# A change to a kernel

A Trainium2 kernel in raw Bass. Each change is traced through the code before it is run; then its result is given, and at the end why.

## The inputs

From the reference program:

~~~python
D_MODEL = 1024
BATCH = 1
SEQ = 512
DEPTH = 2
N_AB_LAYERS = (DEPTH + 1) // 2
N_C_LAYERS = DEPTH // 2
M_HEADS = 4
M_QK_DIM = 64
M_V_DIM = 128
M_CHUNK = 64
GATE_SOFTCAP = 15.0
G_HEADS = 4
G_K_DIM = 128
G_V_DIM = 128
G_CHUNK = 64
SHORT_CONV = 4
C_HEADS = 8
C_K_DIM = D_MODEL // C_HEADS
C_V_DIM = D_MODEL // C_HEADS
C_CHUNK = 32
D_FF = 2816
FFN_CONV = 3
EPS = 1e-6
M_QK = M_HEADS * M_QK_DIM
M_V = M_HEADS * M_V_DIM
G_QK = G_HEADS * G_K_DIM
G_V = G_HEADS * G_V_DIM
AB_SPLITS = (M_QK, M_QK, M_V, M_V, M_HEADS, M_HEADS, G_QK, G_QK, G_V, G_V, G_HEADS, G_HEADS)
AB_SPLIT_IDX = tuple(int(s) for s in np.cumsum(AB_SPLITS)[:-1])
AB_IN = sum(AB_SPLITS)
AB_MIX = M_V + G_V
C_K_TOTAL = C_HEADS * C_K_DIM
C_MIX = C_HEADS * C_V_DIM
C_IN = 2 * C_K_TOTAL + 2 * C_MIX
DEPTH_2 = 1
CHUNK = 64
HEAD_DIM = 64
POOL_WINDOWS = (2, 4, 8, 16)
POOL_WIDTH = D_MODEL // 4
POOL_GROUP = POOL_WIDTH // len(POOL_WINDOWS)
DSA_WIDTH = 3 * D_MODEL // 8
FOX_WIDTH = 3 * D_MODEL // 8
def setup_inputs(seed=0):
    out = dict(first_inputs(seed))
    for name, value in second_inputs(seed + 1).items():
        if name != "x":
            out[name + "_2"] = value
    return out
def setup_inputs(seed=0):
    import zlib
    import numpy as np
    out = dict(_drawn_inputs(seed))
    spreads = {}
    factors = {'norm_g_2': 8.0, 'pool_scale_2': 4.994, 'fox_bf_2': 3.394, 'final_g_2': 2.8}
    for name, (base, spread) in spreads.items():
        noise = np.random.default_rng([zlib.crc32(name.encode()), seed]).standard_normal(out[name].shape)
        drawn = base * np.exp(spread * noise) if base else spread * noise
        out[name] = __import__('jax').numpy.asarray(drawn.astype(out[name].dtype))
    for name, factor in factors.items():
        out[name] = (out[name] * factor).astype(out[name].dtype)
    return out
~~~

## The kernel

This version passes the check below. Parts that the changes do not touch are left out, as marked.

~~~python
from contextlib import ExitStack
import numpy as np
import concourse.bass as bass
from concourse import mybir
from concourse.alu_op_type import AluOpType as ALU
F32 = mybir.dt.float32
F32R = mybir.dt.float32r
U32 = mybir.dt.uint32
ACT = mybir.ActivationFunctionType
AX = mybir.AxisListType.X
P = 128
T = 512
NT = T // P
D = 1024
KD = D // P
FF = 2816
KF = FF // P
# ... lines 18 to 24 stand in the diff
for _n, _w in _CST:
    CST[_n] = (_at, _w)
# ... lines 27 to 30 left out
COL = {}
# ... lines 32 to 41 left out
        self.eng, self.sem, self.base, self.n = eng, sem, 0, 0
    def link(self, ins):
        self.n += 1
        ins.then_inc(self.sem, 1)
        self.eng.wait_ge(self.sem, self.base + self.n)
# ... lines 47 to 49 left out
        before, per_step = self.enter
# ... lines 51 to 57 left out
class Core:
    def __init__(self, nc, a):
        self.nc, self.a, self.sems, self.old = nc, a, [], []
        sb = nc.alloc_sbuf_tensor
# ... lines 62 to 83 left out
    def sb(self, name, shape, dtype=F32):
        return self.stack.enter_context(self.nc.sbuf_tensor(name, shape, dtype))
    def sem(self, name):
        self.sems.append(self.nc.alloc_semaphore(name))
        return self.sems[-1]
# ... lines 89 to 137 left out
    def turn(self, out, x):
        for c in range(NT):
            s = slice(c * P, (c + 1) * P)
            ins = self.nc.tensor.transpose(out[:, s], x[:, s], self.c("ident"))
        return ins
# ... lines 143 to 152 left out
    def c(self, name, lo=0, hi=None):
        at, w = CST[name]
        return self.cst[:, at + lo:at + (w if hi is None else hi)]
    def p(self, name, i, n=1):
        at, _ = COL[name]
        return self.col[:, bass.ds(at + i, n)]
class Opening:
# ... lines 160 to 163 left out
        sem = k.nc.alloc_semaphore if later else k.sem
# ... lines 165 to 184 left out
    def root(self, act):
# ... lines 186 to 188 left out
        k.nc.scalar.activation(k.rn[:, :], k.rn[:, :], ACT.Exp, scale=-0.5).then_inc(self.rooted, 1)
# ... lines 190 to 203 left out
    def sum(self, pe):
        k = self.k
        pe.wait_ge(self.gathered, KD - 1)
        k.nc.tensor.matmul(self.bank[:, :], k.c("ones"), k.rn[:, :], start=True, stop=True).then_inc(self.summed, 1)
    def project(self, pe, groups, ones=None):
# ... lines 209 to 232 left out
        for j in range(4):
# ... lines 234 to 238 left out
            if j == (0 if ones else 2) and not self.later:
                if ones:
                    pe.wait_ge(ones, 16)
# ... lines 242 to 249 left out
def load_inputs(k, gain, gate, ahead):
# ... lines 251 to 257 left out
    l0, l1 = k.p("lb", 0, HC), k.p("lb", HC, HC)
    ng = COL["gains"][1]
    with nc.Block() as block:
# ... lines 261 to 289 left out
        def _(act):
# ... lines 291 to 306 left out
            nc.scalar.activation(t[:, 1:3, :], t[:, 1:3, :], ACT.Exp).then_inc(powered, 1)
# ... lines 308 to 343 left out
class KTiles:
# ... lines 345 to 357 left out
        ins = k.product(k.ps[m][:, :], [x[:, m * P:(m + 1) * P] for x in k.ws[2 + s]], [x[:, :] for x in self.sp2[s]], start, stop)
# ... lines 359 to 364 left out
    def multiply(self, pe, free):
        k, last = self.k, self.tiles - 2
        def step(i, s, start):
            self.wait_tile(pe, 2 * i + s)
            for m in range(KD):
                if start:
                    free(m)
                ins = self.product(pe, s, m, start, False)
            ins.then_inc(k.proj_done, 1)
# ... lines 374 to 411 left out
class Halves:
# ... lines 413 to 423 left out
    def turn(self, n):
        return n + 2 if n == 7 and self.ahead else n
    def wait_tile(self, eng, n):
        eng.wait_ge(self.k.w_split, self.base + self.turn(n) + 1)
# ... lines 428 to 433 left out
    def split_low(self, eng, n, other=False):
# ... lines 435 to 438 left out
        eng.wait_ge(k.w_high, self.base + self.turn(n) + 1)
# ... lines 440 to 452 left out
        ins = k.product(k.ps[m][:, :], [x[:, c:c + P] for x in k.ws[s]], self.u[j], j == 0, j == KD - 1)
# ... lines 454 to 462 left out
def half_out(k, tag, half, gain_post, gain_next, reload=()):
# ... lines 464 to 472 left out
    with nc.Block() as block:
# ... lines 474 to 484 left out
        def _(pe):
# ... lines 486 to 493 left out
            for i, c in enumerate(parts):
                nc.tensor.matmul(k.ps[i][:, c], k.c("ones"), k.rstd[:, c], start=True, stop=False)
                pe.wait_ge(squared, KD + i)
                nc.tensor.matmul(k.ps[i][:, c], k.c("ones"), square(KD - 1)[:, c], start=False, stop=True).then_inc(summed, 1)
# ... lines 498 to 500 left out
        def _(act):
# ... lines 502 to 517 left out
            for i, c in enumerate(parts):
                act.wait_ge(summed, i + 1)
                ch.link(nc.scalar.activation(k.rstd[:, c], k.ps[i][:, c], ACT.Ln, bias=k.epsc[:, 0:1], scale=1.0 / D))
                nc.scalar.activation(k.rstd[:, c], k.rstd[:, c], ACT.Exp, scale=-0.5).then_inc(rooted, 1)
# ... lines 522 to 567 left out
def half_last(k, half, gain):
# ... lines 569 to 577 left out
    with nc.Block() as block:
# ... lines 579 to 585 left out
        def _(pe):
# ... lines 587 to 594 left out
            nc.tensor.matmul(k.ps[0][:, :], k.c("ones"), sums[:, :], start=True, stop=False)
            pe.wait_ge(squared, KD)
            nc.tensor.matmul(k.ps[0][:, :], k.c("ones"), square(KD - 1), start=False, stop=True).then_inc(summed, 1)
        @block.scalar
        def _(act):
# ... lines 600 to 609 left out
            nc.scalar.activation(k.rstd[:, :], k.rstd[:, :], ACT.Exp, scale=-0.5).then_inc(rooted, 1)
# ... lines 611 to 631 left out
def ffn(k, tag, layer, gain_next, ahead):
    nc, sem = k.nc, k.sem
# ... lines 634 to 661 left out
    with nc.Block() as block:
# ... lines 663 to 684 left out
        def _(pe):
            k.go(first)
            def step(i, start):
                for s in range(4):
                    k.wait_split(pe, 4 * i + s)
                    if not start:
                        pe.wait_ge(conv_done, 4 * i - 3 + s)
                    elif s == 0:
                        k.project(bank(i, s)[:, :], s, None, 0, KD - 2)
                        opened.sum(pe)
                        k.project(bank(i, s)[:, :], s, None, KD - 2, KD).then_inc(k.proj_done, 1)
                        continue
                    elif s == 3:
                        pe.wait_ge(opened.rooted, 1)
                    k.project(bank(i, s)[:, :], s).then_inc(k.proj_done, 1)
# ... lines 700 to 709 left out
            for i, c in enumerate(parts):
                nc.tensor.matmul(k.ps[i][:, c], k.c("ones"), k.rstd[:, c], start=True, stop=False)
                pe.wait_ge(squared, KD + i)
                nc.tensor.matmul(k.ps[i][:, c], k.c("ones"), square(KD - 1)[:, c], start=False, stop=True).then_inc(summed, 1)
# ... lines 714 to 716 left out
        def _(act):
# ... lines 718 to 721 left out
            def step(i):
                start, after, last = (isinstance(i, int) and i == x for x in (0, 1, n - 1))
                for s in range(4):
                    if start and s == 3 or after and s == 1:
                        high(2, 1 if after else 0)
                    elif s < 2 and not start and not after:
                        high(i, s + 2)
                    elif s >= 2 and not start and not after and not last:
                        high(i + 1, s - 2)
                    elif last and s == 3:
                        k.wait_product(act, 4 * n - 2)
                        k.split_high(act, 2, n)
                    act.wait_ge(taken, 4 * i + s + 1)
                    if not start:
                        act.wait_ge(mul_done, 2 * i - 1 + s // 2)
                    nc.scalar.activation(cg[:, s, :], bank(i, s)[:, :], ACT.Identity, bias=coef(4 * i + s, 3), scale=coef(4 * i + s, 2)).then_inc(tap_done, 1)
                    if s % 2:
                        act.wait_ge(conv_done, 4 * i + s)
                        nc.scalar.activation(cg[:, s - 1, :], cg[:, s - 1, :], ACT.Silu).then_inc(silu_done, 1)
                    if last and s == 1:
                        kt.src(act, 0)
# ... lines 743 to 769 left out
            for i, c in enumerate(parts):
                act.wait_ge(summed, i + 1)
                ch.link(nc.scalar.activation(k.rstd[:, c], k.ps[i][:, c], ACT.Ln, bias=k.epsc[:, 0:1], scale=1.0 / D))
                nc.scalar.activation(k.rstd[:, c], k.rstd[:, c], ACT.Exp, scale=-0.5).then_inc(rooted, 1)
# ... lines 774 to 785 left out
        def _(dve):
            k.go(first)
            ch = Chain(dve, chained)
            def step(i):
                start, after, last = (isinstance(i, int) and i == x for x in (0, 1, n - 1))
                for s in range(4):
                    if last and s == 3:
                        k.split_low(dve, 2, 4 * n)
                    k.wait_product(dve, 4 * i + s)
                    nc.vector.tensor_tensor(bank(i, s)[:, :], bank(i, s)[:, :], k.rn[:, :], ALU.mult).then_inc(taken, 1)
                    if start and s == 3 or after and s == 1:
                        k.split_low(dve, 1 if after else 0, 9 if after else 8)
                    elif s < 2 and not start and not after:
                        k.split_low(dve, s + 2, 4 * i + s + 2)
                    elif s >= 2 and not start and not after and not last:
                        k.split_low(dve, s - 2, 4 * i + s + 2)
                    elif last and s == 2:
                        kt.rest(dve, 0)
                    dve.wait_ge(tap_done, 4 * i + s + 1)
                    ch.link(nc.vector.scalar_tensor_tensor(cg[:, s, 1:T], bank(i, s)[:, 0:T - 1], coef(4 * i + s, 1), cg[:, s, 1:T], ALU.mult, ALU.add))
                    nc.vector.scalar_tensor_tensor(cg[:, s, 2:T], bank(i, s)[:, 0:T - 2], coef(4 * i + s, 0), cg[:, s, 2:T], ALU.mult, ALU.add).then_inc(conv_done, 1)
# ... lines 807 to 835 left out
            def add(m, c=slice(0, T), n=1):
# ... lines 837 to 867 left out
HC = 8
@phase
def hgrn2(k, weights, half):
    nc = k.nc
    sem = k.sem
    sb = k.sb
    H = HC
    scale = P ** -0.5
    q, kk, v, gate = (sb(f"c_{s}", [P, T], F32) for s in ("q", "k", "v", "gate"))
    qraw, graw, vraw = (sb(f"c_{s}_raw", [P, T], F32) for s in ("q", "g", "v"))
    fbuf, ef, sig, logf, G, E, kdf, qd, kd, kdt, at, osb = (
# ... lines 879 to 884 stand in the diff
    b_x = [b_x0, b_x1]
    R = 4
    k.opened()
    (f_taken, q_taken, g_taken, raw_ready, v_turned, v_ready, f_clamped, sig_ready, ft_ready, logf_ready, q_ready, gate_ready, g_ready,
     kdf_ready, e_ready, kd_ready, qd_ready, tr_done, kdt_ready, kv_done, s_ready, diff_ready, lexp_ready, x_ready, lv_done, at_done,
     o_done, osb_ready, osq_ready, nrm_done, rs_ready, y_ready, ch_act, ch_dve) = (sem("c_" + s) for s in (
# ... lines 891 to 900 stand in the diff
        return k.c(name, lo, lo + P).rearrange("p (a l) -> p a l", a=1).to_broadcast([P, NT, P])
    def blocks(x, b):
# ... lines 903 to 908 stand in the diff
        return h - 1, (l + R if l + R < NL else l)
    with nc.Block() as block:
# ... lines 911 to 924 left out
        def _(pe):
# ... lines 926 to 944 left out
            def fill(h, n):
                if h == 0:
                    project(1, slots_first[n], slots_first[n + 1])
                elif h < H - 1:
                    project(h + 1, slots_next[n], slots_next[n + 1])
                else:
# ... lines 951 to 958 stand in the diff
                ins.then_inc(lv_done, 1)
            def norm(h):
                pe.wait_ge(osq_ready, h + 1)
                nc.tensor.matmul(b_kv[:, :], k.c("ones"), k.sq[:, 0, :], start=True, stop=True).then_inc(nrm_done, 1)
# ... lines 963 to 995 stand in the diff
                    s = slice(c * P, (c + 1) * P)
                    ins = nc.tensor.matmul(b_o[:, s], v[:, s], at[:, s], start=True, stop=c == 0)
                    if c:
                        if c == 1:
                            pe.wait_ge(s_ready, h + 1)
# ... lines 1001 to 1007 stand in the diff
            half.tile(pe, 4, (4, 5, 7))
# ... lines 1009 to 1012 left out
        def _(act):
# ... lines 1014 to 1017 left out
            def early(h):
                act.wait_ge(f_clamped, h + 1)
                ch.link(nc.scalar.activation(ef[:, :], fbuf[:, :], ACT.Exp, scale=-1.0))
                ch.link(nc.scalar.activation(sig[:, :], ef[:, :], ACT.Ln, bias=1.0))
                nc.scalar.activation(sig[:, :], sig[:, :], ACT.Exp, scale=-1.0).then_inc(sig_ready, 1)
            def log(h):
                act.wait_ge(ft_ready, h + 1)
                nc.scalar.activation(logf[:, :], fbuf[:, :], ACT.Ln).then_inc(logf_ready, 1)
# ... lines 1026 to 1033 stand in the diff
                if h:
# ... lines 1035 to 1041 stand in the diff
            def decay_keys(h):
                act.wait_ge(g_ready, h + 1)
                nc.scalar.activation(kdf[:, :], kdf[:, :], ACT.Exp, scale=-1.0).then_inc(kdf_ready, 1)
# ... lines 1045 to 1050 stand in the diff
                ch.link(nc.scalar.activation(k.rstd[:, :], b_kv[:, :], ACT.Ln, bias=k.epsc[:, 0:1], scale=1.0 / P))
                nc.scalar.activation(k.rstd[:, :], k.rstd[:, :], ACT.Exp, scale=-0.5).then_inc(rs_ready, 1)
            def values(h):
                act.wait_ge(v_turned, h + 1)
                nc.scalar.activation(v[:, :], b_v[:, :], ACT.Copy).then_inc(v_ready, 1)
# ... lines 1056 to 1065 left out
            def step(h):
                if h:
                    root(h - 1)
                values(h)
                high(h + 1, 3)
                exps(h, 4)
                exps(h, 5)
                high(h + 2, 0)
                exps(h, 6)
                early(h + 1)
                log(h + 1)
                silu_q(h + 1)
# ... lines 1078 to 1086 stand in the diff
                high(h + 2, 2)
                decay(h + 1)
                output(h)
            def last_step(h):
# ... lines 1091 to 1095 left out
                exps(h, 4)
                half.high(act, 2)
                exps(h, 5)
                half.high(act, 3)
                exps(h, 6)
# ... lines 1101 to 1123 left out
            for l in range(R):
                exps(0, l)
            decay_keys(0)
            decay(0)
            for h in range(H - 1):
                step(h)
            last_step(H - 1)
        @block.gpsimd
        def _(pool):
            def factor(h, l):
                b = LEVELS[l]
# ... lines 1135 to 1153 stand in the diff
            for l in range(R):
                factor(0, l)
            for h in range(H):
                step(h)
            for n in range(4, 7):
                half.split_low(pool, n, other=n == 4)
        @block.vector
# ... lines 1161 to 1172 stand in the diff
            def take(h, s, out, done):
                k.wait_product(dve, 4 * h + s)
# ... lines 1175 to 1180 left out
            def take_q(h):
                if h:
                    dve.wait_ge(q_ready, h)
# ... lines 1184 to 1188 left out
            def keys(h):
                dve.wait_ge(sig_ready, h + 1)
                lb, omlb = k.lb[:, 0, h:h + 1], k.lb[:, 1, h:h + 1]
                ch.link(nc.vector.tensor_scalar(sig[:, :], sig[:, :], omlb, None, ALU.mult))
# ... lines 1193 to 1198 stand in the diff
                if h:
                    dve.wait_ge(e_ready, h)
                ch.link(nc.vector.tensor_tensor_scan(G[:, :], k.c("reset"), logf[:, :], 0.0, ALU.mult, ALU.add))
            def decay_keys(h):
                if h:
# ... lines 1204 to 1220 stand in the diff
                ch.link(nc.vector.tensor_copy(S[:, 0, :], b_kv[:, 0:P]))
                ch.link(nc.vector.scalar_tensor_tensor(S[:, 1, :], S[:, 0, :], E[:, 2 * P - 1:2 * P], b_kv[:, P:2 * P], ALU.mult, ALU.add))
                nc.vector.scalar_tensor_tensor(S[:, 2, :], S[:, 1, :], E[:, 3 * P - 1:3 * P], b_kv[:, 2 * P:3 * P], ALU.mult, ALU.add).then_inc(s_ready, 1)
            def out(h):
                dve.wait_ge(osb_ready, h + 1)
                dve.wait_ge(gate_ready, h + 1)
                ch.link(nc.vector.tensor_tensor(gate[:, :], gate[:, :], osb[:, :], ALU.mult))
# ... lines 1228 to 1238 stand in the diff
                merge(h, 3)
# ... lines 1240 to 1251 stand in the diff
                low(h + 2, 1)
# ... lines 1253 to 1264 stand in the diff
                merge(h, 3)
                half.low(dve, 4)
                low(h + 1, 3)
                merge(h, 4)
                half.low(dve, 5)
                merge(h, 5)
                half.low(dve, 6)
# ... lines 1272 to 1284 stand in the diff
                step(h)
# ... lines 1286 to 1288 left out
HA = 4
CAP = 15.0
@phase
def mlstm(k, weights, ahead):
    nc = k.nc
    sem, sb = k.sem, k.sb
# ... lines 1295 to 1298 left out
    R = sb("gate_rows", [HA, 11, T], F32)
    A = sb("decay_rate", [HA, 1], F32)
    r_i, r_f, r_a, r_b, r_sp, r_F, r_Aa, r_M, r_e, r_abs, r_G = (R[:, i, :] for i in range(11))
    acc, vraw, on, bcm = (sb(f"m_{s}", [P, T], F32) for s in "acc v_raw on M".split())
# ... lines 1303 to 1305 left out
    q, kk = (sb(f"m_{s}", [P, T], F32) for s in "q k".split())
# ... lines 1307 to 1322 left out
    (qk_taken, og_taken, v_taken, v_turned, v_ready, v_ones, tapped, convolved, qk_ready, og_clamped, og_ready, m_spread, bcm_ready, arg_ready, d_ready,
     d_masked, st_done, wt_ready, num_done, den_taken, squared, tot_ready, on_scaled, o_turned, y_ready, ch_act, ch_dve, ch_pool) = (sem("m_" + s) for s in (
         "qk_taken og_taken v_taken v_turned v_ready v_ones tapped convolved qk_ready og_clamped og_ready m_spread bcm_ready arg_ready d_ready "
         "d_masked st_done wt_ready num_done den_taken squared tot_ready on_scaled o_turned y_ready ch_act ch_dve ch_pool").split())
    def cs(c):
        return slice(c * P, (c + 1) * P)
# ... lines 1329 to 1334 left out
    with nc.Block() as block:
# ... lines 1336 to 1360 left out
        def _(pe):
# ... lines 1362 to 1378 left out
            def turn_rows(bank, rows):
                for kind, row in enumerate(rows):
                    for c in range(NT):
                        at = (kind * NT + c) * HA
                        ins = nc.tensor.transpose(bank[:, at:at + HA], row[:, cs(c)], k.c("ident", 0, HA)[0:HA, :])
# ... lines 1384 to 1386 left out
            def turn_v(h):
                pe.wait_ge(v_taken, h + 1)
                k.turn(b2, vraw).then_inc(v_turned, 1)
            def turn_o(h):
# ... lines 1391 to 1393 left out
                k.turn(b4, on).then_inc(o_turned, 1)
            def score(h, j):
                if j >= 2:
                    pe.wait_ge(wt_ready, NT * h + j - 1)
                nc.tensor.matmul(b_s[j % 2][:, 0:T - j * P], kk[:, cs(j)], q[:, j * P:T], start=True, stop=True).then_inc(st_done, 1)
# ... lines 1399 to 1405 left out
            def body(h):
# ... lines 1407 to 1409 left out
                def fill(count):
                    for _ in range(min(count, len(units))):
                        g, s, m = units.pop(0)
                        project(g, s, m, m + 1)
# ... lines 1414 to 1459 left out
        def _(act):
# ... lines 1461 to 1467 left out
            def silu(h):
# ... lines 1469 to 1472 left out
                nc.scalar.activation(kk[0:DK, :], acc[DK:P, :], ACT.Silu).then_inc(qk_ready, 1)
            def values(h):
                act.wait_ge(v_turned, h + 1)
                nc.scalar.activation(v1s[h % 2][:, :, 0:P], b2[:, :].rearrange("p (c l) -> p c l", l=P), ACT.Copy).then_inc(v_ready, 1)
            def sigmoid(h):
# ... lines 1478 to 1481 left out
                nc.scalar.activation(og, og, ACT.Exp, scale=-1.0).then_inc(og_ready, 1)
            def decays(h):
                act.wait_ge(arg_ready, h + 1)
                nc.scalar.activation(Ws[h % 2], Ws[h % 2], ACT.Exp, scale=-1.0).then_inc(d_ready, 1)
# ... lines 1486 to 1499 left out
            def body(h):
# ... lines 1501 to 1524 left out
                if h == 2:
                    act.wait_ge(cols_done, 1)
                    nc.scalar.activation(k.cols[:, 3, :, :], k.cols[:, 3, :, :], ACT.Exp)
                    nc.scalar.activation(k.cols[:, 4:6, :, :], k.cols[:, 4:6, :, :], ACT.Exp, scale=-1.0).then_inc(cols_exp, 1)
# ... lines 1529 to 1548 left out
            nc.scalar.activation(mcols[:, 1, :, :], mcols[:, 1, :, :], ACT.Exp).then_inc(e_ready, 1)
            ch.link(nc.scalar.activation(r_b, r_b, ACT.Ln, bias=1.0))
            nc.scalar.activation(r_b, r_b, ACT.Exp, scale=-1.0).then_inc(b_ready, 1)
# ... lines 1552 to 1562 left out
                    ins = nc.gpsimd.tensor_tensor(w, w, k.c("upper"), ALU.mult)
# ... lines 1564 to 1582 left out
        def _(dve):
# ... lines 1584 to 1594 left out
            def take_v(h):
                if h:
                    dve.wait_ge(v_turned, h)
# ... lines 1598 to 1711 left out
def delta(k, weights, out_tiles):
    nc = k.nc
    sem, sb = k.sem, k.sb
    H, NL = HA, len(LEVELS)
    scale = P ** -0.5
    q, kk, v, rk, dec, db, EG, Y, nwT, vn, on, vb = (sb("g_" + s, [P, T], F32) for s in "q k v rk dec db EG Y nwT vn o vb".split())
# ... lines 1718 to 1721 left out
    S = sb("g_S", [P, NT - 1, P], F32)
# ... lines 1723 to 1746 left out
    def chunks(x, lo=0, n=NT):
        return x[:, lo * P:(lo + n) * P].rearrange("p (c l) -> p c l", l=P)
    def mask(name, lo=0, n=NT):
        return k.c(name, lo, lo + P).rearrange("p (a l) -> p a l", a=1).to_broadcast([P, n, P])
# ... lines 1751 to 1760 left out
    with nc.Block() as block:
# ... lines 1762 to 1779 left out
        def _(pe):
# ... lines 1781 to 1798 left out
            def turn(bank, x):
                for c in range(NT):
                    ins = nc.tensor.transpose(bank[:, cs(c)], x[:, cs(c)], k.c("ident"))
                return ins
# ... lines 1803 to 1806 left out
            def norms(h):
# ... lines 1808 to 1811 left out
                nc.tensor.matmul(bq[:, :], k.c("ones"), k.sq[:, 0, :], start=True, stop=True)
                nc.tensor.matmul(bk[:, :], k.c("ones"), k.sq[:, 1, :], start=True, stop=True).then_inc(nrm_qk, 1)
            def keys(h):
# ... lines 1815 to 1817 left out
                four(bq, kk, q).then_inc(kk_done, 1)
                if h:
                    pe.wait_ge(vb_ready, h)
                turn(bt_, kk).then_inc(k_turned, 1)
            def turn_o(h):
# ... lines 1823 to 1829 left out
                turn(b_out(h), on).then_inc(o_turned, 1)
# ... lines 1831 to 1850 left out
            def recur(h, fill):
                at, qd, kb, kd = ats[h % 2], qds[h % 2], kbs[h % 2], kds[h % 2]
                pe.wait_ge(t_ready, t_at(h, NL - 1, 1))
# ... lines 1854 to 1856 left out
                pe.wait_ge(qd_ready, h + 1)
# ... lines 1858 to 1884 left out
            def body(h):
                n, f = h + 1, h + 2
                def fill(l, i):
                    if n == H and (l, i) > (1, 0):
                        lo = 2 * l + i - 3
                        mix(lo, lo + 1)
                    if n == 1 and l in (1, 2):
                        lo = 2 + 2 * l + i
                        project(3, n, lo, lo + 1)
                    if 1 < n < H and l <= 3:
                        lo = 2 * l + i
                        project(3, n, lo, lo + 1)
                    if l > 4:
                        lo = 2 * (2 * (l - 5) + i)
                        if f < H:
                            project(0, f, lo, lo + 2)
# ... lines 1901 to 1912 left out
                        ins = nc.tensor.transpose(b_y[a][:, cs(c)], bt(h, 0)[:, cs(c)], k.c("ident"))
# ... lines 1914 to 1926 left out
                turn(b2, v).then_inc(v_turned, 1)
# ... lines 1928 to 2124 left out
        def _(pool):
# ... lines 2126 to 2131 left out
                ch.link(nc.gpsimd.tensor_tensor(chunks(dec), chunks(dec), mask("upper"), ALU.mult))
                nc.gpsimd.tensor_tensor(db[:, :], dec[:, :], k.bcg[:, 1, h, :], ALU.mult).then_inc(db_ready, 1)
            def decayed(h):
                pool.wait_ge(eg_ready, h + 1)
                pool.wait_ge(qk_ready, h + 1)
                nc.gpsimd.tensor_tensor(qds[h % 2][:, :], q[:, :], EG[:, :], ALU.mult).then_inc(qd_ready, 1)
            def blocks(h, l):
                if l == 0:
                    pool.wait_ge(masked, h + 1)
                for a in range(2):
# ... lines 2142 to 2146 left out
                    nc.gpsimd.tensor_tensor(chunks(bt(h, l), 2 * a, 2), chunks(Ats[h % 2], 2 * a, 2), mask("levels", l * P, 2), ALU.mult).then_inc(bt_ready, 1)
# ... lines 2148 to 2175 left out
        def _(dve):
# ... lines 2177 to 2206 left out
            def first_level(h):
# ... lines 2208 to 2210 left out
                    nc.vector.tensor_tensor(two(TB[:, a, 1, :]), mask("ident", n=2), two(half(bt(h, 0), a)), ALU.subtract)
                for a in range(2):
                    dve.wait_ge(y_done, t_at(h, 0, a))
                    nc.vector.tensor_tensor(two(TB[:, a, 0, :]), mask("ident", n=2), two(half(b_y[a], a)), ALU.subtract).then_inc(t_ready, 1)
# ... lines 2215 to 2304 left out
def shared_inputs(k, weights, pool_w, ahead):
    nc = k.nc
    sem, sb = k.sem, k.sb
# ... lines 2308 to 2347 left out
    with nc.Block() as block:
        @block.sync
        def _(sp):
            sp.dma_start(pw[:, :, :], pool_w).then_inc(pw_loaded, 16)
            for n, tile in enumerate(ahead):
                k.wait_split(sp, 4 + n if n < 3 else NW - 2 + n)
                k.load(sp, n % 3, tile)
                if n == 2:
# ... lines 2356 to 2358 left out
                    sp.dma_start(k.fb[:, :, :], forget_rows.rearrange("(a h) t -> a h t", a=1).to_broadcast([P, HF, T])).then_inc(forget_in, 16)
# ... lines 2360 to 2374 left out
                ins = nc.tensor.transpose(k.ps[7][:, t * HI:(t + 1) * HI], r_w[:, t * P:(t + 1) * P], k.c("ident", 0, HI)[0:HI, :])
# ... lines 2376 to 2460 left out
                    ch.link(nc.vector.tensor_tensor(s[:, t * P:], s[:, t * P:], k.c("chunkdiag"), ALU.add))
# ... lines 2462 to 2480 left out
class Choice:
# ... lines 2482 to 2494 left out
    def finish(self, dve):
# ... lines 2496 to 2498 left out
        nc.vector.tensor_copy(bias[:, 0:P], self.k.c("chunkdiag")).then_inc(self.done, 1)
# ... lines 2500 to 2502 left out
def attention(k, fox_weights, dsa_weights, half):
    nc = k.nc
    sem, sb = k.sem, k.sb
    NF, NI = HF // 2, 2 * NT
    NP = 2 * NF
    R = 4
    items = [(a, t) for t in reversed(range(NT)) for a in range(2)]
    qs, ks, gates = ([first, sb(f"a_{s}1", [P, T], F32)] for first, s in ((k.q0, "q"), (k.k0, "k"), (k.gate0, "gate")))
    vraw = sb("a_v_raw", [P, T], F32)
# ... lines 2512 to 2518 left out
    (v_turned, v_copied, gate_done, st_done, logits_ready, max_ready, exp_done, inverted, p_ready, turned, pt_ready, pv_done, y_ready, masked) = (
        sem(f"a_{s}") for s in (
            "v_turned v_copied gate_done st_done logits_ready max_ready exp_done inverted p_ready turned pt_ready pv_done y_ready masked").split())
# ... lines 2522 to 2531 left out
    with nc.Block() as block:
# ... lines 2533 to 2549 left out
        def _(pe):
# ... lines 2551 to 2571 left out
            def turn(i, n):
                pe.wait_ge(p_ready, NI * i + n + 1)
                if i or n:
                    pe.wait_ge(pt_ready, NI * i + n)
                for j in range(items[n][1] + 1):
                    ins = nc.tensor.transpose(b_t[:, j * P:(j + 1) * P], L[:, n % R, j * P:(j + 1) * P], k.c("ident"))
                ins.then_inc(turned, 1)
# ... lines 2579 to 2600 left out
            def body(i):
# ... lines 2602 to 2607 left out
                k.turn(k.ps[3], vraw).then_inc(v_turned, 1)
# ... lines 2609 to 2634 left out
        def _(act):
# ... lines 2636 to 2644 left out
            def body(i):
                nxt2, end = i < NP - 1, i == NP - 1
                def exp(n):
                    act.wait_ge(max_ready, NI * i + n + 1)
                    l = L[:, n % R, 0:(items[n][1] + 1) * P]
                    nc.scalar.activation(l, l, ACT.Exp, bias=st[:, n, 0:1], accum_out=st[:, n, 1:2]).then_inc(exp_done, 1)
# ... lines 2651 to 2654 left out
                def turn(n):
                    t = items[n][1]
                    act.wait_ge(turned, NI * i + n + 1)
                    if i or n >= 2:
                        act.wait_ge(pv_done, NI * i + n - 1)
                    nc.scalar.activation(PT[:, n % 2, 0:(t + 1) * P], b_t[:, 0:(t + 1) * P], ACT.Copy).then_inc(pt_ready, 1)
# ... lines 2661 to 2663 left out
                act.wait_ge(v_turned, i + 1)
# ... lines 2665 to 2713 left out
        def _(dve):
            raws = (qs, ks, (graw, graw), (vraw, vraw))
            def take(i, s):
# ... lines 2717 to 2719 left out
                if i and s == 3:
                    dve.wait_ge(v_turned, i)
# ... lines 2722 to 2730 left out
            def body(i):
# ... lines 2732 to 2735 left out
                for n, (a, t) in enumerate(items):
                    w, g = (t + 1) * P, NI * i + n
                    dve.wait_ge(st_done, g + 1)
                    if g >= R:
                        dve.wait_ge(turned, g + 1 - R)
                    l = L[:, n % R, 0:w]
                    if fox:
                        d = b_s[a][:, w - P:w]
                        nc.vector.tensor_tensor(d, d, k.c("causal"), ALU.add).then_inc(masked, 1)
# ... lines 2745 to 2802 left out
def constants():
    i = np.arange(P)
    s, l = i[:, None], i[None, :]
    parts = {
        "ident": s == l,
        "ones": np.ones((P, P)),
# ... lines 2809 to 2814 stand in the diff
        "rcount": np.concatenate([1.0 / np.minimum(np.arange(T)[None, :] + 1, np.where(i < 64, a, b)[:, None]) for a, b in ((2, 4), (8, 16))], 1),
    }
    return np.concatenate([np.asarray(parts[n], np.float32) for n, _ in _CST], 1)
# ... lines 2818 to 2864 left out
def layout_2(d):
    w = d["w_in_2"][0]
    names = ("pv", 256), ("pg", 256), ("dq", 384), ("dk", 384), ("dv", 384), ("dg", 384), ("iq", 256), ("ik", 32), ("iw", 8), ("fq", 384), ("fk", 384), ("fv", 384), ("fg", 384), ("ff", 6)
    part, at = {}, 0
# ... lines 2869 to 2894 left out
~~~

## The check

Each version is built for the chip and then run in the instruction-level simulator with its race detector on. The run must end, and the outputs must be finite and agree with the reference within bounds. A version can fail by a data race, a semaphore race, a deadlock, NaN or inf, wrong values, a read of memory that it has not written, or a refusal by the build. The simulator fills memory that was never written with NaN and refuses most reads of bytes that still belong to an earlier tile. The race detector takes semaphore waits and drains, with what follows from them, as order. Queue order serves between TensorE's matmuls and transposes, except in the row-tile case below; on another engine it does not order a compute instruction's write after an earlier compute instruction's read, whatever the distance. It also counts as data races, when nothing orders them, two engines on one PSUM bank and 32-partition quadrant, reads included; two matmuls from different row tiles of one tiling mode into one bank and quadrant; and two Pool instructions in which different Q7 cores both read or both write the same 16 partitions, the cores being counted from each operand's start partition. A wait on an engine's compute instruction covers its earlier compute instructions. Most reads of SBUF or PSUM bytes last written under another tensor's name are refused, padding included.

## Change 1, to the kernel above

~~~diff
--- before.py
+++ after.py
@@ -18,7 +18,7 @@
 EPS = 1e-6
 BIG = 1e30
 LEVELS = [1 << n for n in range(7)]
-_CST = [("ident", P), ("ones", P), ("upper", P), ("causal", P), ("chunkdiag", P), ("levels", P * len(LEVELS)),
+_CST = [("ident", P), ("ones", P), ("upper", P), ("causal", P), ("chunkdiag", P), ("quad", P), ("levels", P * len(LEVELS)),
         ("reset", T), ("rcount", 2 * T), ("sel", 6 * P)]
 CST = {}
 _at = 0
@@ -879,6 +879,7 @@
         sb(f"c_{s}", [P, T], F32) for s in ("f", "ef", "sig", "logf", "G", "E", "kdf", "qd", "kd", "kdt", "attn", "o"))
     dif = sb("c_dif", [P, 4, T], F32)
     tick = sb("c_tick", [P, 4], F32)
+    mid = sb("c_mid", [P, T // 4], F32)
     X = sb("c_X", [P, 4, T], F32)
     S = sb("c_S", [P, NT - 1, P], F32)
     b_f, b_q, b_g, b_v, b_x0, b_x1, b_kv, b_o = k.ps
@@ -891,10 +892,13 @@
          "f_taken q_taken g_taken raw_ready v_turned v_ready f_clamped sig_ready ft_ready logf_ready q_ready gate_ready g_ready "
          "kdf_ready e_ready kd_ready qd_ready tr_done kdt_ready kv_done s_ready diff_ready lexp_ready x_ready lv_done at_done "
          "o_done osb_ready osq_ready nrm_done rs_ready y_ready ch_act ch_dve").split())
+    mid_ready = sem("c_mid_ready")
     NL = len(LEVELS)
-    slots_first = [10, 12, 14, 16, 18, 20, 22, 24, 26, 27, 29, 32]
-    slots_next = [0, 3, 6, 9, 12, 15, 18, 21, 24, 25, 28, 32]
-    slots_last = [0, 0, 3, 6, 9, 12, 15, 18, 21, 23, 25, 28]
+    QL = 2
+    NM = NL - QL + 1
+    slots_first = [16, 16, 18, 20, 22, 24, 26, 28, 30, 32]
+    slots_next = [0, 4, 8, 12, 15, 18, 21, 24, 28, 32]
+    slots_last = [0, 0, 4, 8, 12, 15, 18, 21, 24, 28]
     def chunks(x):
         return x[:, :].rearrange("p (c l) -> p c l", l=P)
     def mask(name, lo):
@@ -903,6 +907,8 @@
         return x.rearrange("p (n e b) -> p n e b", e=2, b=b)
     def x_at(h, l):
         return NL * h + l + 1
+    def m_at(h, l):
+        return NM * h + max(l, 1)
     def freed(h, l):
         if l >= R:
             return h, l - R
@@ -951,8 +957,8 @@
                     mix(slots_last[n], slots_last[n + 1])
             def level(h, l):
                 pe.wait_ge(x_ready, x_at(h, l))
-                if l >= 1:
-                    pe.wait_ge(at_done, 8 * h + l)
+                if l > QL:
+                    pe.wait_ge(at_done, m_at(h, l - 2))
                 for c in range(NT):
                     xc = X[:, l % R, c * P:(c + 1) * P]
                     ins = nc.tensor.matmul(b_x[(l + 1) % 2][:, c * P:(c + 1) * P], xc, xc, start=True, stop=True)
@@ -963,33 +969,36 @@
             def core(h):
                 if h == 0:
                     project(1, 0, slots_first[0])
-                pe.wait_ge(q_ready, h + 1)
-                pe.wait_ge(diff_ready, x_at(h, 0))
+                    pe.wait_ge(raw_ready, h + 1)
+                    k.turn(b_v, vraw).then_inc(v_turned, 1)
+                pe.wait_ge(x_ready, x_at(h, 1))
                 for c in range(NT):
-                    ins = nc.tensor.matmul(b_x0[:, c * P:(c + 1) * P], kk[:, c * P:(c + 1) * P], q[:, c * P:(c + 1) * P], start=True, stop=True)
+                    s = slice(c * P, (c + 1) * P)
+                    ins = nc.tensor.matmul(b_x0[:, s], X[:, 0, s], X[:, 1, s], start=True, stop=True)
                 ins.then_inc(lv_done, 1)
                 if h:
                     norm(h - 1)
                 fill(h, 0)
-                pe.wait_ge(raw_ready, h + 1)
-                k.turn(b_v, vraw).then_inc(v_turned, 1)
-                for l in range(NL):
+                if h:
+                    pe.wait_ge(raw_ready, h + 1)
+                    k.turn(b_v, vraw).then_inc(v_turned, 1)
+                for l in range(QL, NL):
                     level(h, l)
-                    fill(h, l + 1)
+                    fill(h, l - QL + 1)
                 pe.wait_ge(kd_ready, h + 1)
                 if h:
                     pe.wait_ge(rs_ready, h)
                 for c in range(NT - 1):
                     ins = nc.tensor.transpose(b_kv[:, c * P:(c + 1) * P], kd[:, c * P:(c + 1) * P], k.c("ident"))
                 ins.then_inc(tr_done, 1)
-                fill(h, 8)
+                fill(h, 6)
                 pe.wait_ge(kdt_ready, h + 1)
                 pe.wait_ge(v_ready, h + 1)
                 for c in range(NT - 1):
                     ins = nc.tensor.matmul(b_kv[:, c * P:(c + 1) * P], kdt[:, c * P:(c + 1) * P], v[:, c * P:(c + 1) * P], start=True, stop=True)
                 ins.then_inc(kv_done, 1)
-                fill(h, 9)
-                pe.wait_ge(at_done, 8 * h + 8)
+                fill(h, 7)
+                pe.wait_ge(at_done, m_at(h, NL - 1))
                 if h == 0:
                     pe.wait_ge(f_taken, 2)
                 for c in range(NT):
@@ -1001,7 +1010,7 @@
                             pe.wait_ge(qd_ready, h + 1)
                         ins = nc.tensor.matmul(b_o[:, s], S[:, c - 1, :], qd[:, s], start=False, stop=True)
                 ins.then_inc(o_done, 1)
-                fill(h, 10)
+                fill(h, 8)
             for h in range(H):
                 core(h)
             norm(H - 1)
@@ -1026,8 +1035,8 @@
             def silu_q(h):
                 act.wait_ge(q_taken, h + 1)
                 if h:
-                    act.wait_ge(lv_done, 8 * (h - 1) + 1)
                     act.wait_ge(x_ready, NL * h)
+                    act.wait_ge(qd_ready, h)
                 nc.scalar.activation(q[:, :], qraw[:, :], ACT.Silu).then_inc(q_ready, 1)
             def silu_gate(h):
                 act.wait_ge(g_taken, h + 1)
@@ -1035,7 +1044,14 @@
                     act.wait_ge(y_ready, h)
                 nc.scalar.activation(gate[:, :], graw[:, :], ACT.Silu).then_inc(gate_ready, 1)
             def exps(h, l):
-                act.wait_ge(diff_ready, x_at(h, l))
+                if l < QL:
+                    if l == 0:
+                        act.wait_ge(diff_ready, m_at(h, 0))
+                        if h:
+                            act.wait_ge(x_ready, x_at(h - 1, 1 + R))
+                    nc.scalar.activation(dif[:, 1 - l, :], dif[:, 0, :], ACT.Exp, scale=2.0 * l - 1.0).then_inc(lexp_ready, 1)
+                    return
+                act.wait_ge(diff_ready, m_at(h, l))
                 d = blocks(dif[:, l % R, :], LEVELS[l])
                 nc.scalar.activation(d[:, :, 0, :], d[:, :, 0, :], ACT.Exp, scale=-1.0)
                 nc.scalar.activation(d[:, :, 1, :], d[:, :, 1, :], ACT.Exp).then_inc(lexp_ready, 1)
@@ -1045,6 +1061,7 @@
             def decay(h):
                 if h:
                     act.wait_ge(s_ready, h)
+                    act.wait_ge(qd_ready, h)
                 nc.scalar.activation(E[:, :], G[:, :], ACT.Exp).then_inc(e_ready, 1)
             def root(h):
                 act.wait_ge(nrm_done, h + 1)
@@ -1078,9 +1095,9 @@
                 silu_gate(h)
                 nc.scalar.preload_act_table_set(LNEXP)
                 exps(h + 1, 0)
+                exps(h + 1, 1)
                 turned_keys(h)
                 high(h + 2, 1)
-                exps(h + 1, 1)
                 exps(h + 1, 2)
                 exps(h + 1, 3)
                 decay_keys(h + 1)
@@ -1135,19 +1152,27 @@
                 pool.wait_ge(lexp_ready, x_at(h, l))
                 h0, l0 = freed(h, l)
                 if h0 >= 0:
-                    pool.wait_ge(lv_done, 8 * h0 + l0 + 2)
+                    pool.wait_ge(lv_done, m_at(h0, l0))
+                if l < QL:
+                    nc.gpsimd.tensor_tensor(X[:, l, :], (kk, q)[l][:, :], dif[:, 1 - l, :], ALU.mult).then_inc(x_ready, 1)
+                    return
                 d, x = blocks(dif[:, l % R, :], b), blocks(X[:, l % R, :], b)
                 nc.gpsimd.tensor_tensor(x[:, :, 0, :], blocks(kk[:, :], b)[:, :, 0, :], d[:, :, 0, :], ALU.mult)
                 nc.gpsimd.tensor_tensor(x[:, :, 1, :], blocks(q[:, :], b)[:, :, 1, :], d[:, :, 1, :], ALU.mult).then_inc(x_ready, 1)
-            def step(h):
+            def decayed(h):
                 pool.wait_ge(kdf_ready, h + 1)
                 nc.gpsimd.tensor_tensor(kd[:, :], kk[:, :], kdf[:, :], ALU.mult).then_inc(kd_ready, 1)
                 pool.wait_ge(e_ready, h + 1)
                 if h:
                     pool.wait_ge(o_done, h)
                 nc.gpsimd.tensor_tensor(qd[:, :], q[:, :], E[:, :], ALU.mult).then_inc(qd_ready, 1)
+            def step(h):
+                if h:
+                    decayed(h)
                 for l in range(R, NL):
                     factor(h, l)
+                if h == 0:
+                    decayed(h)
                 if h < H - 1:
                     for l in range(R):
                         factor(h + 1, l)
@@ -1161,12 +1186,21 @@
         def _(dve):
             ch = Chain(dve, ch_dve)
             def diff(h, l):
+                if l == 0:
+                    g = G[:, :].rearrange("p (n b) -> p n b", b=4)
+                    nc.vector.tensor_tensor(mid[:, :], g[:, :, 1], g[:, :, 2], ALU.add).then_inc(mid_ready, 1)
+                    dve.wait_ge(mid_ready, h + 1)
+                    if h:
+                        dve.wait_ge(x_ready, x_at(*freed(h, 0)))
+                    both = mid[:, :].rearrange("p (n b) -> p n b", b=1).to_broadcast([P, T // 4, 4])
+                    nc.vector.scalar_tensor_tensor(dif[:, 0, :].rearrange("p (n b) -> p n b", b=4), both, -0.5, g, ALU.mult, ALU.add).then_inc(diff_ready, 1)
+                    return
                 b = LEVELS[l]
                 g = G[:, :].rearrange("p (n b) -> p n b", b=2 * b)
                 ref = g[:, :, b - 1:b].to_broadcast([P, T // (2 * b), 2 * b])
                 h0, l0 = freed(h, l)
                 if h0 >= 0:
-                    dve.wait_ge(x_ready, x_at(h0, l0))
+                    dve.wait_ge(x_ready, x_at(h0, max(l0, 1)))
                 nc.vector.tensor_tensor(dif[:, l % R, :].rearrange("p (n b) -> p n b", b=2 * b), g, ref, ALU.subtract).then_inc(diff_ready, 1)
             def low(h, s):
                 k.split_low(dve, s, 4 * h + s)
@@ -1193,6 +1227,7 @@
                 nc.vector.tensor_scalar(fbuf[:, :], sig[:, :], lb, None, ALU.add).then_inc(ft_ready, 1)
                 if h:
                     dve.wait_ge(x_ready, NL * h)
+                    dve.wait_ge(kd_ready, h)
                 nc.vector.tensor_tensor(kk[:, :], ef[:, :], sig[:, :], ALU.mult)
             def scan(h):
                 dve.wait_ge(logf_ready, h + 1)
@@ -1204,17 +1239,21 @@
                     dve.wait_ge(kd_ready, h)
                 nc.vector.tensor_tensor(chunks(kdf), chunks(G), chunks(G)[:, :, P - 1:P].to_broadcast([P, NT, P]), ALU.subtract).then_inc(g_ready, 1)
             def merge(h, l):
-                dve.wait_ge(lv_done, 8 * h + l + 2)
-                dve.wait_ge(at_done, 8 * h + l + 1)
+                dve.wait_ge(lv_done, m_at(h, l))
+                dve.wait_ge(at_done, m_at(h, l) - 1)
                 if l + R < NL:
                     diff(h, l + R)
                 else:
                     nc.vector.memset(tick[:, l + R - NL:l + R + 1 - NL], 0.0)
                 nc.vector.copy_predicated(chunks(at), mask("levels", l * P).bitcast(U32), chunks(b_x[(l + 1) % 2])).then_inc(at_done, 1)
-            def diagonal(h):
+            def quads(h):
                 take(h, 3, vraw, raw_ready)
-                dve.wait_ge(lv_done, 8 * h + 1)
-                nc.vector.tensor_tensor(chunks(at), chunks(b_x0), mask("ident", 0), ALU.mult).then_inc(at_done, 1)
+                dve.wait_ge(lv_done, m_at(h, 0))
+                if h:
+                    dve.wait_ge(at_done, m_at(h - 1, NL - 1))
+                diff(h, R)
+                nc.vector.copy_predicated(chunks(at), mask("quad", 0).bitcast(U32), chunks(b_x0)).then_inc(at_done, 1)
+                diff(h, R + 1)
             def state(h):
                 dve.wait_ge(e_ready, h + 1)
                 dve.wait_ge(kv_done, h + 1)
@@ -1228,11 +1267,9 @@
                 dve.wait_ge(rs_ready, h + 1)
                 nc.vector.scalar_tensor_tensor(k.y[:, h, :], gate[:, :], k.p("cnorm", h), k.rstd[:, :], ALU.mult, ALU.mult).then_inc(y_ready, 1)
             def step(h):
-                diagonal(h)
-                merge(h, 0)
+                quads(h)
                 if h:
                     out(h - 1)
-                merge(h, 1)
                 low(h + 1, 3)
                 merge(h, 2)
                 clamp(h + 1)
@@ -1240,12 +1277,12 @@
                 low(h + 2, 0)
                 merge(h, 4)
                 keys(h + 1)
+                merge(h, 5)
                 take_q(h + 1)
-                merge(h, 5)
                 scan(h + 1)
                 diff(h + 1, 0)
                 merge(h, 6)
-                for l in range(1, R):
+                for l in range(QL, R):
                     diff(h + 1, l)
                 state(h)
                 decay_keys(h + 1)
@@ -1253,12 +1290,10 @@
                 take_g(h + 1)
                 low(h + 2, 2)
             def last_step(h):
-                diagonal(h)
+                quads(h)
                 half.low(dve, 0)
-                merge(h, 0)
                 half.low(dve, 1)
                 out(h - 1)
-                merge(h, 1)
                 half.low(dve, 2)
                 merge(h, 2)
                 half.low(dve, 3)
@@ -1272,13 +1307,15 @@
                 merge(h, 6)
                 state(h)
                 out(h)
+            ch.link(nc.vector.memset(at[:, :], 0.0))
             clamp(0)
             take_q(0)
             take_g(0)
             low(1, 2)
             keys(0)
             scan(0)
-            for l in range(R):
+            diff(0, 0)
+            for l in range(QL, R):
                 diff(0, l)
             decay_keys(0)
             for h in range(H - 1):
@@ -2809,6 +2846,7 @@
         "upper": s <= l,
         "causal": np.where(l <= s, 0.0, -BIG),
         "chunkdiag": np.where(l < (s // 64 + 1) * 64, 0.0, -BIG),
+        "quad": (s // 4 == l // 4) & (s <= l),
         "levels": np.concatenate([(s // (2 * b) == l // (2 * b)) & (s // b % 2 == 0) & (l // b % 2 == 1) for b in LEVELS], 1),
         "sel": np.repeat(s == np.arange(6)[None, :], P, 1),
         "reset": np.broadcast_to((np.arange(T) % P != 0).astype(np.float32), (P, T)),
~~~

### Trace

1. Hunks in diff order.
 - Constants: `quad`, one more P columns of cst.
 - Buffers: `mid` [P,128].
 - Semaphores and indices: `mid_ready`; `QL`=2, `NM`=6, new slots, `m_at`.
 - PE: `level` and `core` use one quad product into b_x0 in place of the diagonal and levels 0 and 1.
 - ACT: `silu_q` and `decay` gain qd_ready waits. `exps` gets a branch for l<2 on dif slots 0 and 1. exps(h+1,1) moves next to exps(h+1,0).
 - Pool: `factor` gets a branch, and `decayed` is split out of step.
 - DVE: `diff(0)` goes through mid, `keys` waits on kd_ready, and `quads` replaces `diagonal`, with a memset of `at`. The orders of merges and diffs change.
 - Host table: `quad`.

2. Algebra. `mid` = G[4n+1]+G[4n+2], and dif slot 0 = G - mid/2. exps with l=0 has scale -1, in dif[:,0], out dif[:,1]. With l=1 the scale is +1, in and out dif[:,0]. `factor` forms X0 = kk·dif[:,1] = kk·exp(-(G-m)) and X1 = q·dif[:,0] = q·exp(G-m). The product X0ᵀX1 gives kk[s]q[l]exp(G[l]-G[s]), which is right for s<=l in a quad. The mask `(s // 4 == l // 4) & (s <= l)` covers the diagonal and old levels 0 and 1; levels 2 to 6 cover the rest. Places outside the masks stay zero through `ch.link(nc.vector.memset(at[:, :], 0.0))`. Exponents can now be positive, up to about 1.5 steps of log decay. Overflow of a single exponential would need a step near -58, and the clamp's constant is in left-out lines. The printed lines do not show this failing.

3. Do the counts agree? lv_done per head: quad 1 plus levels 2..6 is 6. at_done: quads 1 plus five merges is 6. diff_ready: diffs 0,2,3,4,5,6 in that order is 6, and `m_at(h,l)` gives 1,2,3,4,5,6 for them. In `quads` the order is diff 4, copy, diff 5, then merge 2 does diff 6, so the values match. lexp_ready and x_ready keep 7 per head with `x_at`. For h=1, l=0, freed gives (0,4) and lv_done 4; l=3 gives (0,3) and 3. Both are the last reader of that X slot. Counts close.

4. PSUM banks. Level 2 writes b_x[1], whose last reader merge(h-1,6) is covered by the wait at_done `m_at(h-1,6)` before b_o. Level 3 writes b_x0 after at_done m_at(h,1), the quad copy. Level 4 waits for 2, and so on. The quad matmul into b_x0 follows merge(h-1,5), also covered. Closed.

5. Can it hang? PE core(0) projects 0..16, then waits raw_ready 1 from `quads(0)`, whose take needs only group 0's product. Then x_ready 2 needs exps 0,1 of head 0, fed by diff(0,0) before the loop. For a middle head, clamp(h+1) after merge 2 needs product f, complete at slot 8 in fill 1, right after level 2. take_q(h+1) after merge 5 needs slot 16, inside fill 4 (15..18) after level 5. take_g needs slot 24, reached by fill 6. Pool's `decayed(h)` before its factors waits o_done h, from the previous core. ACT decay(h+1) waits s_ready and qd_ready of h, neither of which depends on it. In the last head, exps 4..6 need diffs issued in quads and merge 2. No cycle shows in the printed lines.

6. `mid` on DVE. The write increments mid_ready and DVE waits h+1 before reading. The next head's write against the earlier read by the scalar_tensor_tensor: that one increments diff_ready, ACT waits on it, then lexp_ready, Pool, x_ready, and DVE waits later x_ready values. Ordered. The write of dif[:,0] waits x_ready for (h-1,4), the last user of slot 0.

7. dif slot 1. exps(h,0) now writes it for head h. Earlier users: for h>0 level 5 of head h-1, read by Pool, closed by `act.wait_ge(x_ready, x_at(h - 1, 1 + R))`. Later, diff(h,5) writes slot 1 and waits x_ready x_at(h,1), and diff(h,4) waits x_at(h, max(0,1)), so both Pool reads are past. Closed.

8. dif slot 0 within ACT. At the start `for l in range(R): exps(0, l)` issues, for head 0:
 - l=0: wait diff_ready 1; activation reads dif[:,0,:], writes dif[:,1,:], increments lexp_ready to 1.
 - l=1: no wait at all (`if l == 0:` guards the only ones); activation writes dif[:,0,:] in place, lexp_ready 2.
 Is the second instruction's write ordered after the first one's read of the same 512 columns? Both are on ScalarE. The check takes only semaphore waits and drains as order there, not queue position, for a write after an earlier read. ACT waits on nothing that lexp_ready 1 leads to between them, and neither instruction is under `ch.link`. The old code's two Exps touched the disjoint halves d[:,:,0,:] and d[:,:,1,:], so this hazard is new. In `step`, `exps(h + 1, 0)` and `exps(h + 1, 1)` also stand back to back, with the same gap. The Trainium skill's VectorE page measures that queue order and the pipeline flush do not make same-engine dependencies safe, and names the ScalarE accumulator case too; it does not grant ScalarE the order needed. The pair stays unordered for all eight heads.

9. Remaining: `kk` rewritten in keys waits kd_ready h and x_ready 7h; `q` rewritten waits qd_ready h and x_ready 7h; E rewritten waits qd_ready. X0 and X1 are read by PE only. Growth is 512 B for mid and 512 B for the constant; the total cannot be formed. The broadcast and stepped operands are ordinary dim patterns in SBUF.

10. Weighing: semaphore counts, banks and algebra hold as far as printed. The one open place is step 8: the in-place Exp on dif[:,0,:] directly behind the Exp that reads it, with no wait. It is present on every schedule from head 0 on. The forecast is that the race detector reports a data race on the dif buffer.

Verdict before the run: it fails with a data race (chance of passing: 10 in 100).

### Result

The version passed the check. It also gave the right result on a Trainium2 chip.

## Why change 1 passed

A near version failed with a data race:

~~~text
RaceCondition: Single-core race (core 0)
READ(c_dif) without proper synchronization with prior op WRITE(c_dif) which is DVE instruction #648, but this READ is only synchronized with DVE instructions through #647.
Prior Instruction I-7849 : DVE TensorTensor out=[dt.float32@c_dif_set+1024:[[2048, 128], [1, 512]]] in=[dt.float32@c_G_set:[[512, 128], [1, 512]], dt.float32@c_G_set+3:[[512, 128], [8, 64], [0, 8]]] op=AluOpType.subtract  update:S[c_diff_ready]++1
Current Instruction I-7062 : ACT Activation wait:S[c_diff_ready]>=1 out=[dt.float32@c_dif_set+1024:[[2048, 128], [8, 64], [1, 4]]] in=[dt.float32@c_dif_set+1024:[[2048, 128], [8, 64], [1, 4]], 0, -1, 0] func=ActivationFunctionType.Exp 
~~~

From that version to this one:

~~~diff
--- before.py
+++ after.py
@@ -909,5 +909,5 @@
         return NL * h + l + 1
     def m_at(h, l):
-        return NM * h + max(l - 1, 1) if l else NM * h + 1
+        return NM * h + max(l, 1)
     def freed(h, l):
         if l >= R:
~~~

The easiest break is the renumbered count behind `m_at`. For head 0, `diff_ready` rises in the order of diffs 0, 2, 3, 4, 5, 6. `return NM * h + max(l, 1)` gives 1, 2, 3, 4, 5, 6, so `act.wait_ge(diff_ready, m_at(h, l))` waits for 2 at level 2.

The near version's `max(l - 1, 1)` gives 1 there, which `diff(0, 0)` already meets. Its message shows exactly that: I-7062 waits `S[c_diff_ready]>=1` and reads `c_dif_set+1024`, slot 2. I-7849 is still the unordered writer, with the level 2 reference `c_G_set+3` and blocks of 8. The deciding rule, from code and message, is that, where no drain or other wait orders the read, a wait on the writing engine's count must reach the increment of the instruction that wrote the slot, or of a later compute instruction on that engine.

The two Exps on `dif[:, 0, :]`, one reading it and the next rewriting it in place, passed in the simulator, and the chip's result was right. No printed line puts a semaphore between them. The check's stated rule for a write after an earlier read gives them no order, yet the run reported nothing. Likely the detector accepts this pair's in-order, same-pattern access; no message says so.

The trace in hindsight. Step 8 went wrong. It ended in "The pair stays unordered for all eight heads", which step 10 turned into a forecast of a reported race. The missing semaphore was read correctly, but the support was not: the VectorE page measures stale reads after a write, including a ScalarE accumulator output used as the next `scale`. It measures no write overtaking an earlier read. Step 8 stretched it to that case. The ScalarE queue is called strict FIFO, and both Exps walk the same 512 columns in the same order, so a late first read was less plausible than claimed. That alone does not prove order, and the check's wording favoured the forecast. What the printed code could have shown was doubt, not a pass.

Step 3 recounted the decisive values correctly, 1 to 6, though it did not pick out level 2 as the riskiest. The counts in steps 4, 5 and 7 also hold. Step 10 rested its forecast on that one pair, and the verdict left only 10 chances in 100 for a pass.

To carry over. When levels are merged and semaphore counts renumbered, list the increments in issue order and check the wait value of the first level after the gap. Do not use a measured read-after-write hazard as proof of a same-engine write-after-read one.
